# A change to a kernel

A Trainium2 kernel in raw Bass. Each change is traced through the code before it is run; then its result is given, and at the end why.

## The inputs

From the reference program:

~~~python
D_MODEL = 1024
BATCH = 1
SEQ = 512
DEPTH = 2
CHUNK = 64
Q_BLOCK = 128
N_A_LAYERS = DEPTH // 2
N_B_LAYERS = DEPTH - N_A_LAYERS
CONV_WIDTH = 31
D_FF = 4 * D_MODEL
N_HEADS = 8
QK_NOPE_DIM = 128
QK_ROPE_DIM = 64
QK_HEAD_DIM = QK_NOPE_DIM + QK_ROPE_DIM
V_HEAD_DIM = 128
Q_LORA_RANK = 384
KV_LORA_RANK = 256
ROPE_BASE = 10000.0
RMS_EPS = 1e-6
LN_EPS = 1e-5
DEPTH_2 = 1
DN_HEADS = 4
DN_HEAD_DIM = 128
DN_WIDTH = DN_HEADS * DN_HEAD_DIM
DN_QKV_WIDTH = 3 * DN_WIDTH
DN_CONV = 4
DN_CHUNK = 64
SWA_HEADS = 8
SWA_KV_HEADS = 2
SWA_HEAD_DIM = 64
SWA_GROUP = SWA_HEADS // SWA_KV_HEADS
SWA_WIDTH = SWA_HEADS * SWA_HEAD_DIM
SWA_KV_WIDTH = SWA_KV_HEADS * SWA_HEAD_DIM
WINDOW = 128
SWA_BLOCK = 128
REL_BUCKETS = 32
REL_MAX_DIST = 128
N_BRANCHES = 2
D_FF_2 = ((8 * D_MODEL // 3 + 255) // 256) * 256
D_IN = DN_QKV_WIDTH + DN_WIDTH + 2 * DN_HEADS + SWA_WIDTH + 2 * SWA_KV_WIDTH + N_BRANCHES * D_MODEL
EPS = 1e-6
_drawn_inputs = setup_inputs
def setup_inputs(seed=0):
    out = dict(first_inputs(seed))
    for name, value in second_inputs(seed + 1).items():
        if name != "x":
            out[name + "_2"] = value
    return out
def setup_inputs(seed=0):
    import zlib
    import numpy as np
    out = dict(_drawn_inputs(seed))
    spreads = {}
    factors = {'conv_b_pw1': 2.763,
     'conv_ln_b': 2.687,
     'mla_q_norm_g': 3.72,
     'attn_norm_2': 8.0,
     'dn_out_norm_2': 8.0,
     'swa_q_norm_2': 8.0,
     'swa_k_norm_2': 8.0,
     'swa_sinks_2': 200.0,
     'rel_bias_2': 23.291,
     'ffn_norm_2': 7.877}
    for name, (base, spread) in spreads.items():
        noise = np.random.default_rng([zlib.crc32(name.encode()), seed]).standard_normal(out[name].shape)
        drawn = base * np.exp(spread * noise) if base else spread * noise
        out[name] = __import__('jax').numpy.asarray(drawn.astype(out[name].dtype))
    for name, factor in factors.items():
        out[name] = (out[name] * factor).astype(out[name].dtype)
    return out
~~~

## The kernel

This version passes the check below. Parts that the changes do not touch are left out, as marked.

~~~python
import math
from contextlib import ExitStack
import concourse.bass as bass
from concourse import mybir
from concourse.alu_op_type import AluOpType as ALU
F32 = mybir.dt.float32
F32R = mybir.dt.float32r
ACT = mybir.ActivationFunctionType
AX_X = mybir.AxisListType.X
P = 128
SEQ = 512
TT = SEQ // P
D = 1024
DT = D // P
# ... lines 15 to 18 left out
PE_TAPS, POOL_TAPS = 4, 7
# ... lines 20 to 23 left out
DN_H, DN_TAPS, DN_CH = 4, 4, 64
SW_H, SW_D = 8, 64
D_FF2 = 2816
FF2_TILES = (8, 8, 6)
CW = 2048
# ... lines 29 to 32 left out
RELW = 3 * P
CONST_COLS = {}
_at = 0
for _name, _n in (("ident", P), ("ones", P), ("half_ones", P), ("inv_mask", 6 * P),
                  ("decay_mask", P), ("decay_mask_t", P), ("tri", P), ("rev", P)):
# ... lines 38 to 40 left out
COLS = {}
_at = 2
for _name, _n in (("max", 8), ("neg_max", 8), ("row_sum", 8), ("inv_sum", 8), ("sink_exp", 8),
                  ("ba", 8 * TT), ("beta", DN_H * TT), ("dt_in", DN_H * TT), ("decay", DN_H * TT),
                  ("abs_in", DN_H * TT), ("soft", DN_H * TT), ("cum", DN_H * TT), ("cum_exp", DN_H * TT),
                  ("beta_exp", DN_H * TT), ("rev_exp", DN_H * TT), ("a_log", DN_H), ("dt_bias", DN_H),
                  ("sinks", SW_H), ("a_exp", DN_H), ("state_decay", 4 * DN_H), ("rel", SW_H)):
# ... lines 48 to 52 left out
for _name, _n in (("mix_pre", 16), ("mix_post", 16), ("ffn_pre", 16), ("ffn_post", 16), ("b_pw1", 16),
                  ("b_dw", 8), ("ln_g", 8), ("ln_b", 8), ("b_pw2", 8), ("q_norm", 3), ("kv_in", 8),
                  ("kv_norm", 2), ("attn_norm", 8), ("dn_out", 1), ("ffn_norm", 8), ("swa_q", 1),
                  ("swa_k", 1), ("w_dw", 8 * TAPS), ("dn_conv", 12 * DN_TAPS)):
    VEC[_name] = _at
    _at += _n
N_VEC = _at
START, WIDTH = {}, []
for _name, _w in (("pw1", [CW] * 8), ("pw2", [CW] * 4), ("ffn_0", [CW] * 32), ("latent", [CW] * 3),
                  ("uk", [512] * 4), ("uq", [768] * 6), ("uv", [512] * 4), ("wo", [CW] * 4),
                  ("ffn_1", [CW] * 32), ("sk", [CW]), ("sq", [CW] * 2), ("sv_ba", [DT * (P + 8)]),
                  ("qkv", [CW] * 6), ("z", [CW] * 2), ("side", [1536] * 8), ("gate0", [CW] * 4),
                  ("dn", [1024] * 4),
                  ("w_out", [CW] * 4), ("ffn_2", [CW] * 30 + [1536] * 4)):
    START[_name] = len(WIDTH)
    WIDTH += _w
# ... lines 69 to 77 stand in the diff
_last = {}
for _i, (_name, _n, _r) in enumerate(STAGES):
    STAGE_NO[_name], SQUARES0[_name], READS0[_name], SQUARES[_name] = _i, _a, _b, _n
    _a += _n
    _b += _r
    _banks = (6, 7) if _name in ("swa_k0", "swa_k1", "swa_q2", "swa_q3", "dn_out1", "dn_out3") else (4, 5)
    STAT_BANKS[_name] = _banks
    ROOTS_BEFORE[_name], READS_BEFORE[_name] = _last.get(_banks, (0, 0))
# ... lines 86 to 93 stand in the diff
    found, c = [], first
    while c < last:
        n = 1
        while c + n < last and WIDTH[c + n] == WIDTH[c] and c + n not in breaks:
            n += 1
        found.append((c, n))
        c += n
    return found
def build(nc, A, out):
    ctx = ExitStack()
    with ctx:
        def sb(name, shape, dt=F32):
            return ctx.enter_context(nc.sbuf_tensor(name, shape, dt))
        def sem(name):
            return ctx.enter_context(nc.semaphore(name))
        wraw = sb("wraw", [P, 2, CW])
        whi = sb("whi", [P, 2, CW], F32R)
        wlo = sb("wlo", [P, 2, CW], F32R)
        resid = sb("resid", [P, DT, SEQ])
        xh = sb("xh", [P, DT, SEQ], F32R)
        xl = sb("xl", [P, DT, SEQ], F32R)
        hh = sb("hh", [P, DT, SEQ], F32R)
        hl = sb("hl", [P, DT, SEQ], F32R)
        Y = sb("Y", [P, DT, SEQ])
        Z = sb("Z", [P, 16, SEQ])
        E = sb("E", [P, 6, SEQ])
        SQ = sb("SQ", [P, 2, SEQ])
        NT = sb("NT", [P, 2, SEQ])
        RS = sb("RS", [P, SEQ])
# ... lines 123 to 125 left out
        ps = ctx.enter_context(nc.psum_tensor("ps", [P, 8, SEQ], F32))
# ... lines 127 to 136 left out
        ident, ones, half_ones = map(const, ("ident", "ones", "half_ones"))
        def vec(name, i=0):
            return PV[:, VEC[name] + i:VEC[name] + i + 1]
        eps_rms, eps_ln = small[:, 0:1], small[:, 1:2]
# ... lines 141 to 152 left out
        rel_scratch = nc.dram_tensor("rel_scratch", (SW_H, P, RELW), F32, kind="Internal")
        sv_tok = E[:, 4, :]
        SLOTS, UNIT0, STAT = 16, 32, 0
        UNIT_SCORE, UNIT_TURN, UNIT_OUT = (5, 4), 6, 7
# ... lines 157 to 174 left out
        HALF = SEQ // 2
        TOK = (slice(0, HALF), slice(HALF, SEQ))
        sq_half = SQ[:, :, :].rearrange("p a (h n) -> p (a h) n", n=HALF)
        presum, PRE_SUMS = NT[:, 0, :], 6
        POST = (ps[:, 4, 0:HALF], ps[:, 5, 0:HALF])
        ROWS, KK, KQ, K_TOK, V_TOK, A_TURN, W_BANK, U_BANK = 5, 2, 3, 0, 1, 5, 0, 1
        LEVEL_P, LEVEL_QR = (0, 1), (2, 3)
        WS, OUT, STATE = 4, 4, 5
        SIDE_GATE, SIDE_TERM = 6, 7
        branch_scratch = nc.dram_tensor("branch_scratch", (DT, P, SEQ), F32, kind="Internal")
        branch_pair = [E[:, 0:2, :], E[:, 2:4, :], E[:, 4:6, :], Y[:, 6:8, :]]
# ... lines 186 to 190 left out
        hi_ready, lo_ready, chunk_done = sem("hi_ready"), sem("lo_ready"), sem("chunk_done")
        pair_free = [sem("pair_free_even"), sem("pair_free_odd")]
# ... lines 193 to 196 left out
        post_sq, post_added, evac_half, half_done, post_summed, post_root, scaled, resid_half = map(
            sem, ("post_sq", "post_added", "evac_half", "half_done", "post_summed", "post_root", "scaled",
                  "resid_half"))
        pre_hi, pre_lo, q_hi, q_lo, pre_sq, pre_added, pre_summed, pre_root = map(
# ... lines 201 to 203 left out
        split_hi, split_done = sem("split_hi"), sem("split_done")
        gate_ready, taps_done, conv_ready = sem("gate_ready"), sem("taps_done"), sem("conv_ready")
        diag_ready, pe_taps_done, products_scaled, products_added = map(
            sem, ("diag_ready", "pe_taps_done", "products_scaled", "products_added"))
        mean_summed, centred = sem("mean_summed"), sem("centred")
        hidden_sq, hidden_hi, hidden_ready = map(sem, ("hidden_sq", "hidden_hi", "hidden_ready"))
        out_stored = sem("out_stored")
        tables_loaded, rows_loaded = sem("tables_loaded"), sem("rows_loaded")
        rel_summed, rel_copied, rel_stored, bias_loaded, rel_ones = map(
            sem, ("rel_summed", "rel_copied", "rel_stored", "bias_loaded", "rel_ones"))
        rotated, roped = sem("rotated"), sem("roped")
        scores_ready, max_ready, probs_ready, probs_scaled, probs_turned, probs_back, pv_done = map(
            sem, ("scores_ready", "max_ready", "probs_ready", "probs_scaled", "probs_turned", "probs_back",
                  "pv_done"))
        slot_done, slot_free, z_free, dn_sq, dn_summed, dn_root, dn_normed = map(
            sem, ("slot_done", "slot_free", "z_free", "dn_sq", "dn_summed", "dn_root", "dn_normed"))
        ba_ready, softplus_in, softplus_out, decay_ready, decay_summed, decay_exps, beta_exp_ready = map(
            sem, ("ba_ready", "softplus_in", "softplus_out", "decay_ready", "decay_summed", "decay_exps",
                  "beta_exp_ready"))
        dn_taps_done, dn_silu_ready = sem("dn_taps_done"), sem("dn_silu_ready")
        spread_ready, rows_summed, products_ready, tokens_turned = map(
            sem, ("spread_ready", "rows_summed", "products_ready", "tokens_turned"))
        row_exp_ready, diffs_ready, decays_ready, a_ready, qk_ready, qe_ready, tok_ready = map(
            sem, ("row_exp_ready", "diffs_ready", "decays_ready", "a_ready", "qk_ready", "qe_ready", "tok_ready"))
        a_turned, at_ready, level_p, level_m, level_qr, level_t, wu_ready, wu_copied = map(
            sem, ("a_turned", "at_ready", "level_p", "level_m", "level_qr", "level_t", "wu_ready", "wu_copied"))
        ws_ready, new_ready, o_ready, o_copied, state_ready = map(
            sem, ("ws_ready", "new_ready", "o_ready", "o_copied", "state_ready"))
# ... lines 232 to 237 stand in the diff
                return vec("w_dw", k * DT + 2 * h + j)
            return PV[:, bass.ds(h * 2 + (VEC["w_dw"] + k * DT + j), 1)]
        def shifted(k, j, h=0):
            t = 2 * h + j if isinstance(h, int) else h * 2 + j
            return U[:, t, k:k + SEQ] if isinstance(h, int) else U[:, bass.ds(t, 1), k:k + SEQ]
        def gated(eng, j, h=0):
            eng.wait_ge(pair_free[j % 2], h + (j // 2 + 1))
        def pair(c):
            return 2 * (c % 2)
        _p = pair(START["sv_ba"])
        sv_ba = ps[:, _p:_p + 2, 0:2 * (P + 8)].rearrange("p b (t n) -> p b t n", t=2)
        def emptied(eng, c, h=0):
            eng.wait_ge(pair_free[c % 2], h + (c // 2 + 1))
        def multiplied(eng, c, h=0):
            eng.wait_ge(chunk_done, h * 2 + (c + 1))
        def post_gain(i):
# ... lines 254 to 260 stand in the diff
            return sets
        def rs_pair(tok=slice(0, SEQ)):
# ... lines 263 to 268 stand in the diff
                p, w = c % 2, WIDTH[c]
                if c >= 2:
                    sp.wait_ge(lo_ready, h * 2 + (c - 1))
                src = A["stream"][c, :, 0:w] if isinstance(h, int) else A["stream"][bass.ds(h * 2 + c, 1), :, 0:w]
                dst = wraw[:, p, 0:w]
                if not isinstance(h, int):
                    src = src.rearrange("a p n -> p (a n)")
                sp.dma_start(dst, src).then_inc(raw_loaded[p], 16)
            sp.dma_start(K[:, 0:2 * P], A["consts"][:, 0:2 * P]).then_inc(ones_loaded, 16)
            for j in range(0, DT, 2):
                sp.dma_start(resid[:, j:j + 2, :], A["x"][:, j:j + 2, :]).then_inc(x_loaded[j // 2], 16)
            sp.dma_start(PV[:, :], A["vecs"]).then_inc(vecs_loaded, 16)
# ... lines 281 to 286 left out
            sp.dma_start(Z[:, 13:16, :], A["tables"]).then_inc(tables_loaded, 16)
            for c, n in runs(2, N_CHUNK, (START["pw2"] + 2, START["ffn_0"] + 4, START["ffn_1"] + 4)
                              + tuple(range(START["side"] + 4, START["side"] + 13))):
                if START["side"] + 4 <= c < START["side"] + 12:
                    j = c - START["side"] - 4
                    emptied(sp, START["side"] + j)
                    sp.dma_start(branch_scratch.ap()[j], RS[:, :]).then_inc(branch_stored, 16)
# ... lines 294 to 306 left out
                if c == START["ffn_1"] + 4:
                    sp.wait_ge(rel_stored, 16)
                    sp.wait_ge(resid_half, DT * (MIX1 + 1))
                    for h in range(SW_H):
                        src = bass.AP(rel_scratch, h * P * RELW + P - 1, [[RELW - 1, P], [1, 2 * P]])
# ... lines 312 to 326 left out
        def _(pool):
# ... lines 328 to 358 left out
        def _(act):
            steps = [0]
            def step(ins):
                steps[0] += 1
                ins.then_inc(act_step, 1)
                act.wait_ge(act_step, steps[0])
            def head(c, h=0):
                if isinstance(h, int) and c + 2 * h >= N_CHUNK:
                    return
                p = c % 2
                w = WIDTH[c + 2 * h] if isinstance(h, int) else CW
                act.wait_ge(raw_loaded[p], h * 16 + 16 * (c // 2 + 1))
                if c >= 2:
                    act.wait_ge(chunk_done, h * 2 + (c - 1))
                act.activation(whi[:, p, 0:w], wraw[:, p, 0:w], ACT.Copy).then_inc(hi_ready, 1)
            def square(stage, src, j=0):
                at = SQUARES0[stage] + j
                if at >= 2:
                    act.wait_ge(squares_summed, at - 1)
                act.activation(SQ[:, at % 2, :], src, ACT.Square).then_inc(squares_ready, 1)
            def root(stage, n_feat, eps):
                sums, rt = STAT_BANKS[stage]
                act.wait_ge(squares_summed, SQUARES0[stage] + SQUARES[stage])
                if READS_BEFORE[stage]:
                    act.wait_ge(root_read, READS_BEFORE[stage])
                step(act.activation(ps[:, rt, :], ps[:, sums, :], ACT.Ln, scale=1.0 / n_feat, bias=eps))
                act.activation(ps[:, rt, :], ps[:, rt, :], ACT.Exp, scale=-0.5).then_inc(root_ready, 1)
            def stats(stage, src, ready, n_feat, eps):
                for j in range(SQUARES[stage]):
# ... lines 388 to 401 stand in the diff
                    act.activation(dst(j), NT[:, (SPLIT0[name] + j) % 2, :], ACT.Copy).then_inc(split_hi, 1)
            def root_table():
                act.preload_act_table_set("natural_log_exp_and_others")
            def boundary(i):
                last = LAST[i]
                def post_square(m, half):
                    if half:
                        emptied(act, last - 3 + m)
                    else:
                        act.wait_ge(evac_half, 2 * i + m - 1)
                    s = 2 * (m - 2)
                    act.activation(sq_half[:, s:s + 2, :], Y[:, 2 * m:2 * m + 2, TOK[half]],
                                   ACT.Square).then_inc(post_sq, 1)
                def post_root_of(half):
                    act.wait_ge(post_summed, 2 * i + half + 1)
                    step(act.activation(POST[half], POST[half], ACT.Ln, scale=1.0 / D, bias=eps_rms))
                    act.activation(POST[half], POST[half], ACT.Exp, scale=-0.5).then_inc(post_root, 1)
                def high(s, j, half):
                    (name, at, hi, _), hi_sem, _, _ = pre_norms(i)[s]
                    act.wait_ge(resid_half, DT * i + DT // 2 * half + j // 2 + 1)
                    act.activation(hi[:, j, TOK[half]], resid[:, j, TOK[half]], ACT.Copy,
                                   scale=vec(name, at + j)).then_inc(hi_sem, 1)
                def pre_squares(half):
                    for m in range(DT // 2):
                        act.wait_ge(resid_half, DT * i + DT // 2 * half + m + 1)
# ... lines 427 to 462 left out
            def pre_root_of(i):
                act.wait_ge(pre_summed, i + 1)
                sums = ps[:, PRE_SUMS, :]
                step(act.activation(sums, sums, ACT.Ln, scale=1.0 / D, bias=eps_rms))
                act.activation(RS[:, :], sums, ACT.Exp, scale=-0.5).then_inc(pre_root, 1)
                if i == FFN1:
                    act.activation(ps[:, ROOT, :], sums, ACT.Exp, scale=-0.5).then_inc(root_ready, 1)
# ... lines 470 to 482 left out
            c0 = START["pw1"]
            with act.Fori(0, 4) as h:
                for j in range(2):
# ... lines 486 to 494 left out
                    for i in range(POOL_TAPS):
# ... lines 496 to 498 left out
                        act.activation(product[i].unsqueeze(1), shifted(PE_TAPS + i, j, h), ACT.Copy,
                                       scale=tap(PE_TAPS + i, j, h)).then_inc(products_scaled, 1)
# ... lines 501 to 504 left out
            base = SPLIT0["ln"]
            for j in range(DT):
# ... lines 507 to 509 left out
                step(act.activation(NT[:, (base + j) % 2, :], Y[:, j, :], ACT.Silu,
                                    scale=vec("ln_g", j), bias=vec("ln_b", j)))
                act.activation(hh[:, j, :], NT[:, (base + j) % 2, :], ACT.Copy).then_inc(split_hi, 1)
            root_table()
            c0 = START["pw2"]
            boundary(MIX0)
            def ffn(layer):
                c0 = START[f"ffn_{layer}"]
# ... lines 518 to 634 left out
            def unit_exps(u):
# ... lines 636 to 639 left out
                for h in range(2):
                    at = ps[:, UNIT_SCORE[u % 2], h * 2 * P:h * 2 * P + unit_keys(u)]
# ... lines 642 to 718 left out
            for t in range(TT):
# ... lines 720 to 744 left out
                act.activation(vb_u[par], ps[:, U_BANK, :], ACT.Copy).then_inc(wu_copied, 1)
# ... lines 746 to 749 left out
            def merge_gates(m):
                c = START["gate0"] + m
                multiplied(act, c)
                act.activation(Z[:, 4 + 2 * m:6 + 2 * m, :], ps[:, pair(c):pair(c) + 2, :],
                               ACT.Sigmoid).then_inc(pair_free[c % 2], 1)
                head(c + 2)
            act.wait_ge(o_copied, 2 * TT)
            base = SPLIT0["dn"]
            for m in range(2):
                for i in (2 * m, 2 * m + 1):
                    square(f"dn_out{i}", Z[:, i, :])
                merge_gates(m)
                root_table()
                for i in (2 * m, 2 * m + 1):
                    root(f"dn_out{i}", P, eps_rms)
                for i in (2 * m, 2 * m + 1):
                    act.wait_ge(gated_ready, i + 1)
                    act.activation(hh[:, 4 + i, :], NT[:, (base + i) % 2, :], ACT.Copy).then_inc(split_hi, 1)
# ... lines 768 to 799 stand in the diff
            def step(ins):
                steps[0] += 1
                ins.then_inc(dve_step, 1)
                dve.wait_ge(dve_step, steps[0])
            def take_root(stage):
                dve.wait_ge(root_ready, STAGE_NO[stage] + 1)
            def norm_split(name, src, gain, hi, lo, n=8, between=None):
                take_root(name)
                base = SPLIT0[name]
                def rest(j):
                    dve.wait_ge(split_hi, base + j + 1)
                    dve.tensor_tensor(lo(j), NT[:, (base + j) % 2, :], hi(j), ALU.subtract).then_inc(split_done, 1)
                for j in range(n):
                    if between:
                        between(j)
                    if base + j >= 2:
                        dve.wait_ge(split_done, base + j - 1)
                    dve.scalar_tensor_tensor(out=NT[:, (base + j) % 2, :], in0=src(j), scalar=gain(j),
                                             in1=ps[:, ROOT, :], op0=ALU.mult, op1=ALU.mult).then_inc(root_read, 1)
                    if j:
                        rest(j - 1)
                rest(n - 1)
            def boundary(i, full, evacuate):
                last = LAST[i]
# ... lines 824 to 830 left out
                def scale(j, half):
                    dve.scalar_tensor_tensor(out=Y[:, j, TOK[half]], in0=Y[:, j, TOK[half]], scalar=post_gain(i)(j),
                                             in1=POST[half], op0=ALU.mult, op1=ALU.mult).then_inc(scaled, 1)
                def add(m, half):
# ... lines 835 to 837 left out
                def low(s, j, half):
                    (name, at, hi, lo), hi_sem, lo_sem, base = pre_norms(i)[s]
                    dve.wait_ge(hi_sem, base + DT * half + j + 1)
                    dve.scalar_tensor_tensor(out=lo[:, j, TOK[half]], in0=resid[:, j, TOK[half]], scalar=vec(name, at + j),
                                             in1=hi[:, j, TOK[half]], op0=ALU.mult,
                                             op1=ALU.subtract).then_inc(lo_sem, 1)
                def weights_low(c):
                    p, w = c % 2, WIDTH[c]
                    dve.wait_ge(hi_ready, c + 1)
                    dve.wait_ge(lo_ready, c)
                    multiplied(dve, c - 2)
                    dve.tensor_tensor(wlo[:, p, 0:w], wraw[:, p, 0:w], whi[:, p, 0:w],
                                      ALU.subtract).then_inc(lo_ready, 1)
# ... lines 851 to 928 left out
            def gate(j, h=0):
                dve.wait_ge(gate_ready, h * 2 + (j + 1))
                at = j % 2
# ... lines 932 to 984 left out
                    dve.tensor_tensor(hl[:, j - 2, :], NT[:, (SPLIT0["ln"] + j - 2) % 2, :], hh[:, j - 2, :],
                                      ALU.subtract).then_inc(split_done, 1)
# ... lines 987 to 1235 left out
            def spread_decay(t):
                k0 = COLS["decay"][0] + DN_H * t
# ... lines 1238 to 1269 left out
            for t in range(TT):
                par = t % 2
                tok = slice(t * P, (t + 1) * P)
# ... lines 1273 to 1284 left out
                c0 = COLS["state_decay"][0] + 8 * par
# ... lines 1286 to 1302 left out
                for lv in range(6):
                    mask = const("inv_mask")[:, lv * P:(lv + 1) * P].unsqueeze(1).to_broadcast([P, 2, P])
                    for g in range(2):
                        hs = slice(g * HALF, (g + 1) * HALF)
                        if lv:
                            dve.wait_ge(level_p, 10 * t + 2 * lv + g - 1)
                            src = ps[:, LEVEL_P[g], 0:HALF]
                        else:
                            src = a_mat[:, hs]
# ... lines 1312 to 1340 left out
            base = SPLIT0["dn"]
            def gated_rest(i):
                dve.wait_ge(split_hi, base + i + 1)
                dve.tensor_tensor(hl[:, 4 + i, :], NT[:, (base + i) % 2, :], hh[:, 4 + i, :],
                                  ALU.subtract).then_inc(split_done, 1)
            for i in range(DN_H):
                take_root(f"dn_out{i}")
                dve.scalar_tensor_tensor(out=Z[:, i, :], in0=Z[:, i, :], scalar=vec("dn_out"),
                                         in1=ps[:, STAT_BANKS[f"dn_out{i}"][1], :],
                                         op0=ALU.mult, op1=ALU.mult).then_inc(root_read, 1)
                dve.wait_ge(root_read, READS0[f"dn_out{i}"] + 1)
                dve.wait_ge(split_done, base + i - 1)
                dve.tensor_tensor(NT[:, (base + i) % 2, :], Z[:, i, :], Z[:, 12 + i, :],
                                  ALU.mult).then_inc(gated_ready, 1)
# ... lines 1355 to 1404 stand in the diff
                n, base = SQUARES[stage], SQUARES0[stage]
                tiles = tiles or range(n)
                if ROOTS_BEFORE[stage] and tiles[0] == 0:
                    pe.wait_ge(root_ready, ROOTS_BEFORE[stage])
                for j in tiles:
# ... lines 1410 to 1422 stand in the diff
                    pe.wait_ge(pair_free[c % 2], h + c // 2)
            def passes(hi, lo, whi_, wlo_):
                return ((whi_, hi), (whi_, lo), (wlo_, hi))
            def project(c, hi, lo, h=0, k_tiles=DT, k0=0, need=None, second=None, second_need=None,
                        paired=True, midway=None, hooks={}):
                start_chunk(c, h)
                p = c % 2
                order = ([(n, k) for k in range(k_tiles) for n in range(2)] if need and paired else
                         [(n, k) for n in range(2) for k in range(k_tiles)])
                for n, k in order:
                    if midway and (n, k) == (1, 0):
                        midway()
                    if (n, k) in hooks:
                        hooks[(n, k)]()
                    if n and second:
                        hi, lo = second
                    if need and n == 0:
                        need(k)
                    if second_need and n == 1:
                        second_need(k)
                    w = slice(k * 2 * P + n * P, k * 2 * P + (n + 1) * P)
                    for q, (wt, xt) in enumerate(passes(hi, lo, whi, wlo)):
                        ins = pe.matmul(ps[:, 2 * p + n, :], wt[:, p, w], xt[:, k0 + k, :],
                                        start=k == 0 and q == 0, stop=k == k_tiles - 1 and q == 2)
                ins.then_inc(chunk_done, 1)
            def project_half(c, half, hi, lo, need=None, second=None, second_need=None, midway=None):
                if half == 0:
                    start_chunk(c)
                p = c % 2
                order = ([(n, k) for k in range(DT) for n in range(2)] if need and not second else
                         [(n, k) for n in range(2) for k in range(DT)])
                for n, k in order:
                    if midway and (n, k) == midway[0]:
                        midway[1]()
                    if n and second:
                        hi, lo = second
                    if need and n == 0:
                        need(k)
                    if second_need and n == 1:
                        second_need(k)
                    w = slice(k * 2 * P + n * P, k * 2 * P + (n + 1) * P)
                    for q, (wt, xt) in enumerate(passes(hi, lo, whi, wlo)):
                        ins = pe.matmul(half_bank(c, half)[:, n, :], wt[:, p, w], xt[:, k, TOK[half]],
                                        start=(n, k, q) == (0, 0, 0), stop=(n, k, q) == (1, DT - 1, 2))
                if half:
                    ins.then_inc(chunk_done, 1)
                elif c in LAST or c + 1 in LAST:
                    ins.then_inc(half_done, 1)
# ... lines 1471 to 1480 left out
            def boundary(i, hi, lo):
                last = LAST[i]
                sets = pre_norms(i)
                def need(s, half):
                    _, _, lo_sem, base = sets[s]
# ... lines 1486 to 1490 left out
                hi, lo = sets[0][0][2:]
                two = i == FFN0
                def pre_sums():
                    pe.wait_ge(pre_added, 2 * i + 2)
                    pe.matmul(ps[:, PRE_SUMS, :], ones, Z[:, 0, :], start=True, stop=True).then_inc(pre_summed, 1)
                for half in range(2):
                    project_half(last + 1, half, hi, lo, need=need(0, half),
                                 midway=((0, 4), lambda: post_sums(i, 1, (3, 4))) if half == 0 else None)
                    project_half(last + 2, half, hi, lo, second=sets[1][0][2:] if two else None,
                                 second_need=need(1, half) if two else None,
                                 midway=((1, 4 if two else 0), pre_sums) if half else None)
            def operand(name):
                return lambda k: pe.wait_ge(split_done, SPLIT0[name] + k + 1)
# ... lines 1504 to 1520 left out
            c0 = START["pw1"]
            project(c0, xh, xl, need=operand("mix0_pre"))
            project(c0 + 1, xh, xl)
            def taps(j, h=0, more=0):
                at = j % 2
# ... lines 1526 to 1759 left out
            def side(n):
                for i in range(side_at[0], side_at[0] + n):
                    j, r = i // 36, i % 36
                    c, p = START["side"] + j, (START["side"] + j) % 2
                    if r < 24:
# ... lines 1765 to 1768 left out
                        k, w0, bank, last, k0 = r // 3, 0, SIDE_GATE, 23, 0
                        hi, lo = xh, xl
                    else:
# ... lines 1772 to 1775 left out
                        k, w0, bank, last, k0 = r // 3 - 8, 1024, SIDE_TERM, 35, 4
                        hi, lo = hh, hl
# ... lines 1778 to 1814 left out
            for t in range(TT):
                par = t % 2
                tok = slice(t * P, (t + 1) * P)
# ... lines 1818 to 1878 left out
                for h, hp in heads:
                    if h % 2 == 0:
                        pe.wait_ge(level_t, 12 * t + 11 + h // 2)
                    up = slice(HALF + h % 2 * P, HALF + (h % 2 + 1) * P)
                    pe.matmul(ps[:, W_BANK, hp], kbe_w[par][:, hp], inverse[h // 2][:, up], start=True, stop=True)
                    ins = pe.matmul(ps[:, U_BANK, hp], inverse[h // 2][:, up], vb_u[par][:, hp], start=True, stop=True)
                ins.then_inc(wu_ready, 1)
            w_state(2 * TT - 2)
            c = START["gate0"]
            project(c, xh, xl, hooks={(0, 4): lambda: chunk_out(2 * TT - 2), (1, 0): lambda: w_state(2 * TT - 1),
                                      (1, 4): lambda: chunk_out(2 * TT - 1)})
            pe.wait_ge(state_ready, 2 * TT)
            for m in range(2):
                project(c + m + 1, xh, xl)
                for i in (2 * m, 2 * m + 1):
                    stats(f"dn_out{i}")
# ... lines 1895 to 1914 stand in the diff
    stream = np.zeros((N_CHUNK, P, CW), np.float32)
    def put(c, w):
        k, n = w.shape[0] // P, w.shape[1]
        stream[c, :, 0:k * n] = w.reshape(k, P, n).transpose(1, 0, 2).reshape(P, k * n)
    def beside(*parts):
        return np.concatenate(parts, axis=1)
    c = START["pw1"]
    w = a["conv_w_pw1"][0]
    for j in range(8):
        put(c + j, beside(w[:, j * P:(j + 1) * P], w[:, D + j * P:D + (j + 1) * P]))
    for name, w, n in (("pw2", a["conv_w_pw2"][0], 4), ("wo", a["mla_w_o"][0], 4), ("w_out", a["w_out_2"][0], 4),
# ... lines 1926 to 1949 left out
    k0, k1 = w[:, 2568:2632], w[:, 2632:2696]
# ... lines 1951 to 2001 left out
    half = ROPE // 2
# ... lines 2003 to 2021 left out
def kernel(**inputs):
# ... lines 2023 to 2027 left out
    A = {n: nc.dram_tensor(n, v.shape, F32, kind="ExternalInput").ap() for n, v in arrays.items()}
# ... lines 2029 to 2032 left out
~~~

## The check

Each version is built for the chip and then run in the instruction-level simulator with its race detector on. The run must end, and the outputs must be finite and agree with the reference within bounds. A version can fail by a data race, a semaphore race, a deadlock, NaN or inf, wrong values, a read of memory that it has not written, or a refusal by the build. The simulator fills memory that was never written with NaN and refuses most reads of bytes that still belong to an earlier tile. The race detector takes semaphore waits and drains, with what follows from them, as order. Queue order serves between TensorE's matmuls and transposes, except in the row-tile case below; on another engine it does not order a compute instruction's write after an earlier compute instruction's read, whatever the distance. It also counts as data races, when nothing orders them, two engines on one PSUM bank and 32-partition quadrant, reads included; two matmuls from different row tiles of one tiling mode into one bank and quadrant; and two Pool instructions in which different Q7 cores both read or both write the same 16 partitions, the cores being counted from each operand's start partition. A wait on an engine's compute instruction covers its earlier compute instructions. Most reads of SBUF or PSUM bytes last written under another tensor's name are refused, padding included.

## Change 1, to the kernel above

~~~diff
--- before.py
+++ after.py
@@ -69,9 +69,9 @@
 N_CHUNK = len(WIDTH)
 STAGES = ([("mix0_pre", 8, 8), ("ln", 8, 8), ("kv", 2, 2), ("q", 3, 3), ("attn2", 0, 8)]
           + [(f"swa_{n}", 1, 1) for n in ("k0", "q0", "k1", "q1", "q2", "q3")]
-          + [(f"dn_out{i}", 1, 1) for i in range(4)] + [("ffn2_pre", 8, 8)])
-MIX0, FFN0, MIX1, FFN1 = range(4)
-LAST = (START["ffn_0"] - 1, START["latent"] - 1, START["ffn_1"] - 1, START["sk"] - 1)
+          + [(f"dn_out{i}", 1, 1) for i in range(4)])
+MIX0, FFN0, MIX1, FFN1, OUT = range(5)
+LAST = (START["ffn_0"] - 1, START["latent"] - 1, START["ffn_1"] - 1, START["sk"] - 1, START["ffn_2"] - 1)
 BY_DVE = {c + i for c in LAST for i in range(3)}
 STAGE_NO, SQUARES0, READS0, SQUARES, STAT_BANKS, ROOTS_BEFORE, READS_BEFORE = {}, {}, {}, {}, {}, {}, {}
 _a = _b = 0
@@ -86,8 +86,7 @@
     _last[_banks] = (_i + 1, _b)
 SPLIT0 = {}
 _a = 0
-for _name, _n in (("mix0_pre", 8), ("ln", 8), ("kv", 2), ("q", 3), ("heads", 8), ("attn2", 8), ("swa", 4), ("dn", 4),
-                  ("merged", 8), ("ffn2_pre", 8)):
+for _name, _n in (("mix0_pre", 8), ("ln", 8), ("kv", 2), ("q", 3), ("heads", 8), ("attn2", 8), ("swa", 4), ("dn", 4)):
     SPLIT0[_name] = _a
     _a += _n
 def runs(first, last, breaks=()):
@@ -232,6 +231,7 @@
         gated_ready, merged_ready, side_gate, side_clamped, side_gated, branch_stored, branch_loaded = map(
             sem, ("gated_ready", "merged_ready", "side_gate", "side_clamped", "side_gated", "branch_stored",
                   "branch_loaded"))
+        merged_hi, gate_scaled, hidden_raw = map(sem, ("merged_hi", "gate_scaled", "hidden_raw"))
         block = ctx.enter_context(nc.Block())
         def tap(k, j, h=0):
             if isinstance(h, int):
@@ -254,7 +254,8 @@
             name, at = (("mix_post", 0), ("ffn_post", 0), ("mix_post", DT), ("ffn_post", DT))[i]
             return lambda j: vec(name, at + j)
         def pre_norms(i):
-            first = (("ffn_pre", 0, xh, xl), ("kv_in", 0, xh, xl), ("ffn_pre", DT, xh, xl), ("attn_norm", 0, hh, hl))[i]
+            first = (("ffn_pre", 0, xh, xl), ("kv_in", 0, xh, xl), ("ffn_pre", DT, xh, xl), ("attn_norm", 0, hh, hl),
+                     ("ffn_norm", 0, xh, xl))[i]
             sets = [(first, pre_hi, pre_lo, 2 * DT * i)]
             if i == FFN0:
                 sets.append((("mix_pre", DT, hh, hl), q_hi, q_lo, 0))
@@ -263,6 +264,18 @@
             return RS[:, tok].unsqueeze(1).to_broadcast([P, 2, tok.stop - tok.start])
         def half_bank(c, half):
             return ps[:, pair(c) + half, :].rearrange("p (n t) -> p n t", n=2)
+        def gate_and_value(c):
+            banks = ps[:, pair(c):pair(c) + 2, :]
+            if c < START["ffn_2"] + 2:
+                return banks[:, :, 0:HALF], banks[:, :, HALF:SEQ]
+            return banks[:, 0:1, :], banks[:, 1:2, :]
+        def in_form(c, t):
+            return t.rearrange("p (a n) -> p a n", n=HALF if c < START["ffn_2"] + 2 else SEQ)
+        def gated_blocks():
+            c0, k0 = START["ffn_2"], 0
+            for n in FF2_TILES:
+                yield c0, n, k0
+                c0, k0 = c0 + n + 4, k0 + n
         @block.sync
         def _(sp):
             def load(c, h=0):
@@ -388,14 +401,6 @@
                     ready(j)
                     square(stage, src(j), j)
                 root(stage, n_feat, eps)
-            def square_pair(stage, src, c, m):
-                if m < 3:
-                    head(c + 2)
-                emptied(act, c)
-                for j in (2 * m, 2 * m + 1):
-                    square(stage, src[:, j, :], j)
-                if m == 3:
-                    head(c + 2)
             def split_heads(name, dst, n=8, j0=0):
                 for j in range(j0, j0 + n):
                     act.wait_ge(root_read, READS0[name] + j + 1)
@@ -768,32 +773,63 @@
             merge_gates(2)
             merge_gates(3)
             for m in range(4):
-                multiplied(act, START["dn"] + m)
-                head(START["dn"] + m + 2)
+                c = START["dn"] + m
+                multiplied(act, c)
+                if m < 3:
+                    head(c + 2)
                 act.wait_ge(merged_ready, m + 1)
-                for j in (2 * m, 2 * m + 1):
-                    act.activation(xh[:, j, :], Y[:, j, :], ACT.Copy).then_inc(split_hi, 1)
+                act.activation(xh[:, 2 * m:2 * m + 2, :], ps[:, pair(c):pair(c) + 2, :], ACT.Copy).then_inc(merged_hi, 1)
+                if m == 3:
+                    head(c + 2)
             root_table()
-            for m in range(4):
-                multiplied(act, START["w_out"] + m)
-                square_pair("ffn2_pre", resid, START["w_out"] + m, m)
-            root("ffn2_pre", D, eps_rms)
-            split_heads("ffn2_pre", lambda j: xh[:, j, :])
-            def gated_block(c0, n, b=0):
+            def out_boundary():
+                last = LAST[OUT]
+                (name, at, hi, _), hi_sem, _, _ = pre_norms(OUT)[0]
+                def added(m, half):
+                    if m < 2 or half:
+                        emptied(act, last - 3 + m)
+                    else:
+                        act.wait_ge(resid_half, DT * OUT + m - 1)
+                def high(j, half):
+                    added(j // 2, half)
+                    act.activation(hi[:, j, TOK[half]], resid[:, j, TOK[half]], ACT.Copy,
+                                   scale=vec(name, at + j)).then_inc(hi_sem, 1)
+                def pre_square(m, tok):
+                    act.activation(Z[:, 2 * m:2 * m + 2, tok], resid[:, 2 * m:2 * m + 2, tok],
+                                   ACT.Square).then_inc(pre_sq, 1)
+                for m in range(2):
+                    head(last - 1 + m)
+                    added(m, 0)
+                    pre_square(m, slice(0, SEQ))
+                added(2, 0)
+                pre_square(2, TOK[0])
+                act.wait_ge(half_done, 2 * OUT + 2)
+                for j in range(DT):
+                    high(j, 0)
+                pre_square(3, TOK[0])
+                head(last + 1)
+                added(2, 1)
+                pre_square(2, TOK[1])
+                head(last + 2)
+                for j in range(DT):
+                    high(j, 1)
+                pre_square(3, TOK[1])
+            out_boundary()
+            head(START["ffn_2"] + 2)
+            pre_root_of(OUT)
+            for c0, n, k0 in gated_blocks():
                 for j in range(n):
                     c = c0 + j
-                    p = c % 2
-                    multiplied(act, c, b * 6)
-                    act.activation(Z[:, p, :], ps[:, 2 * p, :], ACT.Silu).then_inc(gate_ready, 1)
-                    head(c + 2, b * 6)
-                    emptied(act, c, b * 6)
-                    act.activation(hh[:, j, :], Z[:, 2 + p, :], ACT.Copy).then_inc(hidden_hi, 1)
+                    gate, value = gate_and_value(c)
+                    act.wait_ge(gate_scaled, k0 + j + 1)
+                    act.activation(gate, gate, ACT.Silu).then_inc(gate_ready, 1)
+                    if c > START["ffn_2"]:
+                        head(c + 2)
+                    act.wait_ge(hidden_raw, k0 + j + 1)
+                    act.activation(in_form(c, hh[:, j, :]), value, ACT.Copy).then_inc(hidden_hi, 1)
                 for j in range(n, n + 4):
-                    multiplied(act, c0 + j, b * 6)
-                    head(c0 + j + 2, b * 6)
-            with act.Fori(0, 2) as b:
-                gated_block(START["ffn_2"], 8, b)
-            gated_block(START["ffn_2"] + 24, FF2_TILES[2])
+                    multiplied(act, c0 + j)
+                    head(c0 + j + 2)
         @block.vector
         def _(dve):
             steps = [0]
@@ -1355,50 +1391,83 @@
                 if i:
                     gated_rest(i - 1)
             gated_rest(DN_H - 1)
-            def merged_low(m):
-                for j in (2 * m, 2 * m + 1):
-                    dve.wait_ge(split_hi, SPLIT0["merged"] + j + 1)
-                    dve.tensor_tensor(xl[:, j, :], Y[:, j, :], xh[:, j, :], ALU.subtract).then_inc(split_done, 1)
             for m in range(4):
                 c = START["dn"] + m
-                z = Z[:, 4 + 2 * m:6 + 2 * m, :]
+                term, p = ps[:, pair(c):pair(c) + 2, :], c % 2
                 emptied(dve, START["gate0"] + m)
                 multiplied(dve, c)
-                dve.tensor_tensor(z, ps[:, pair(c):pair(c) + 2, :], z, ALU.mult).then_inc(pair_free[c % 2], 1)
-                emptied(dve, c)
+                step(dve.tensor_tensor(term, term, Z[:, 4 + 2 * m:6 + 2 * m, :], ALU.mult))
                 dve.wait_ge(branch_loaded, 16 * (DT // 2))
-                dve.tensor_tensor(Y[:, 2 * m:2 * m + 2, :], z, branch_pair[m], ALU.add).then_inc(merged_ready, 1)
-                if m:
-                    merged_low(m - 1)
-            merged_low(3)
-            def add_output(c, m, h=0):
-                multiplied(dve, c, h)
+                dve.tensor_tensor(term, term, branch_pair[m], ALU.add).then_inc(merged_ready, 1)
+                dve.wait_ge(merged_hi, m + 1)
+                dve.tensor_tensor(xl[:, 2 * m:2 * m + 2, :], term, xh[:, 2 * m:2 * m + 2, :],
+                                  ALU.subtract).then_inc(pair_free[p], 1)
+            def add_output(c, m):
+                multiplied(dve, c)
                 r = resid[:, 2 * m:2 * m + 2, :]
                 dve.tensor_tensor(r, r, ps[:, pair(c):pair(c) + 2, :], ALU.add).then_inc(pair_free[c % 2], 1)
-            for m in range(4):
-                add_output(START["w_out"] + m, m)
-            for m in range(4):
-                emptied(dve, START["w_out"] + m)
-            norm_split("ffn2_pre", lambda j: resid[:, j, :], lambda j: vec("ffn_norm", j),
-                       lambda j: xh[:, j, :], lambda j: xl[:, j, :])
-            def gated_block(c0, n, b=0, base=0):
+            def out_boundary():
+                last = LAST[OUT]
+                (name, at, hi, lo), hi_sem, lo_sem, base = pre_norms(OUT)[0]
+                def weights_low(c):
+                    p, w = c % 2, WIDTH[c]
+                    dve.wait_ge(hi_ready, c + 1)
+                    dve.wait_ge(lo_ready, c)
+                    multiplied(dve, c - 2)
+                    dve.tensor_tensor(wlo[:, p, 0:w], wraw[:, p, 0:w], whi[:, p, 0:w],
+                                      ALU.subtract).then_inc(lo_ready, 1)
+                def add_half(m, half):
+                    c = last - 3 + m
+                    if half:
+                        multiplied(dve, c)
+                    else:
+                        dve.wait_ge(half_done, 2 * OUT + m - 1)
+                    r = resid[:, 2 * m:2 * m + 2, TOK[half]]
+                    dve.tensor_tensor(r, r, half_bank(c, half), ALU.add).then_inc(
+                        pair_free[c % 2] if half else resid_half, 1)
+                def low(j, half):
+                    dve.wait_ge(hi_sem, base + DT * half + j + 1)
+                    dve.scalar_tensor_tensor(out=lo[:, j, TOK[half]], in0=resid[:, j, TOK[half]], scalar=vec(name, at + j),
+                                             in1=hi[:, j, TOK[half]], op0=ALU.mult,
+                                             op1=ALU.subtract).then_inc(lo_sem, 1)
+                add_output(last - 3, 0)
+                add_output(last - 2, 1)
+                weights_low(last)
+                add_half(2, 0)
+                add_half(3, 0)
+                for j in range(DT):
+                    low(j, 0)
+                add_half(2, 1)
+                weights_low(last + 1)
+                add_half(3, 1)
+                weights_low(last + 2)
+                for j in range(DT):
+                    low(j, 1)
+                for half in range(2):
+                    dve.wait_ge(pre_sq, DT * OUT + 4 + 2 * half)
+                    for n in (4, 2, 1):
+                        ins = dve.tensor_tensor(Z[:, 0:n, TOK[half]], Z[:, 0:n, TOK[half]], Z[:, n:2 * n, TOK[half]],
+                                                ALU.add)
+                        if n > 1:
+                            step(ins)
+                    ins.then_inc(pre_added, 1)
+            out_boundary()
+            dve.wait_ge(pre_root, OUT + 1)
+            for c0, n, k0 in gated_blocks():
                 for j in range(n):
                     c = c0 + j
-                    p = c % 2
-                    dve.wait_ge(gate_ready, b * 8 + (8 + base + j + 1))
-                    dve.tensor_tensor(Z[:, 2 + p, :], ps[:, 2 * p + 1, :], Z[:, p, :],
-                                      ALU.mult).then_inc(pair_free[p], 1)
-                    dve.wait_ge(hidden_hi, b * 8 + (base + j + 1))
-                    dve.tensor_tensor(hl[:, j, :], Z[:, 2 + p, :], hh[:, j, :], ALU.subtract).then_inc(hidden_ready, 1)
+                    gate, value = gate_and_value(c)
+                    root, scaled_value = in_form(c, RS[:, :]), in_form(c, Z[:, 2 + c % 2, :])
+                    multiplied(dve, c)
+                    dve.tensor_tensor(gate, gate, root, ALU.mult)
+                    dve.tensor_tensor(scaled_value, value, root, ALU.mult).then_inc(gate_scaled, 1)
+                    dve.wait_ge(gate_ready, DT + k0 + j + 1)
+                    dve.tensor_tensor(value, scaled_value, gate, ALU.mult).then_inc(hidden_raw, 1)
+                    dve.wait_ge(hidden_hi, k0 + j + 1)
+                    dve.tensor_tensor(in_form(c, hl[:, j, :]), value, in_form(c, hh[:, j, :]),
+                                      ALU.subtract).then_inc(pair_free[c % 2], 1)
                 for m in range(4):
-                    c = c0 + n + m
-                    multiplied(dve, c, b * 6)
-                    r = resid[:, 2 * m:2 * m + 2, :]
-                    dve.tensor_tensor(r, r, ps[:, pair(c):pair(c) + 2, :], ALU.add).then_inc(pair_free[c % 2], 1)
-            dve.wait_ge(split_done, SPLIT0["ffn2_pre"] + DT)
-            with dve.Fori(0, 2) as b:
-                gated_block(START["ffn_2"], 8, b)
-            gated_block(START["ffn_2"] + 24, FF2_TILES[2], 0, 16)
+                    add_output(c0 + n + m, m)
         @block.tensor
         def _(pe):
             def stats(stage, weights=ones, tiles=None):
@@ -1410,13 +1479,6 @@
                     pe.wait_ge(squares_ready, base + j + 1)
                     pe.matmul(ps[:, STAT_BANKS[stage][0], :], weights, SQ[:, (base + j) % 2, :], start=j == 0,
                               stop=j == n - 1).then_inc(squares_summed, 1)
-            def post_stats(stage, m):
-                if m < 3 and m:
-                    stats(stage, tiles=range(2 * m - 2, 2 * m))
-                if m == 3:
-                    stats(stage, tiles=range(6, DT))
-            def late_stats(stage, m):
-                return (lambda: stats(stage, tiles=range(4, 6))) if m == 3 else None
             def start_chunk(c, h=0):
                 pe.wait_ge(lo_ready, h * 2 + (c + 1))
                 if c >= 2:
@@ -1895,20 +1957,25 @@
             project(c + 3, xh, xl)
             for m in range(4):
                 project(START["dn"] + m, hh, hl, k_tiles=4, k0=4, need=operand("dn") if m == 0 else None)
-            for m in range(4):
-                project(START["w_out"] + m, xh, xl, need=operand("merged") if m == 0 else None,
-                        midway=late_stats("ffn2_pre", m))
-                post_stats("ffn2_pre", m)
-            pe.wait_ge(split_done, SPLIT0["ffn2_pre"] + 1)
-            def gated_block(c0, n, b=0, base=0):
-                for j in range(n):
-                    project(c0 + j, xh, xl, b * 6, need=operand("ffn2_pre") if j == 0 and base == 0 else None)
+            c = START["w_out"]
+            project(c, xh, xl, need=lambda k: emptied(pe, START["dn"] + k // 2))
+            project(c + 1, xh, xl)
+            project_half(c + 2, 0, xh, xl)
+            project_half(c + 3, 0, xh, xl)
+            project_half(c + 2, 1, xh, xl)
+            project_half(c + 3, 1, xh, xl)
+            def pre_sums():
+                pe.wait_ge(pre_added, 2 * OUT + 2)
+                pe.matmul(ps[:, PRE_SUMS, :], ones, Z[:, 0, :], start=True, stop=True).then_inc(pre_summed, 1)
+            _, _, lo_sem, base = pre_norms(OUT)[0]
+            for half in range(2):
+                project_half(c + 4, half, xh, xl, need=lambda k: pe.wait_ge(lo_sem, base + DT * half + k + 1))
+                project_half(c + 5, half, xh, xl, midway=((1, 0), pre_sums) if half else None)
+            for c0, n, k0 in gated_blocks():
+                for j in range(0 if k0 else 2, n):
+                    project(c0 + j, xh, xl)
                 for m in range(4):
-                    project(c0 + n + m, hh, hl, b * 6, k_tiles=n, need=(lambda k: pe.wait_ge(
-                        hidden_ready, b * 8 + (32 + base + k + 1))) if m == 0 else None)
-            with pe.Fori(0, 2) as b:
-                gated_block(START["ffn_2"], 8, b)
-            gated_block(START["ffn_2"] + 24, FF2_TILES[2], 0, 16)
+                    project(c0 + n + m, hh, hl, k_tiles=n, need=(lambda k: emptied(pe, c0 + k)) if m == 0 else None)
 def pack(inputs):
     import numpy as np
     a = {n: np.asarray(v) for n, v in inputs.items()}
~~~

### Trace

1. Inventory of hunks, in order.
 - Tables: the `ffn2_pre` stage and the `merged`/`ffn2_pre` splits go. `OUT` is the fifth boundary and LAST gains `START["ffn_2"] - 1`.
 - Semaphores: `merged_hi`, `gate_scaled`, `hidden_raw` are added.
 - `pre_norms` gains a fifth row (`ffn_norm`, xh, xl). New helpers are `gate_and_value`, `in_form`, `gated_blocks`.
 - ScalarE: `square_pair` goes. The dn loop copies PSUM to xh, and `out_boundary`, `pre_root_of(OUT)` and an unrolled gated loop follow.
 - VectorE: the merge happens in PSUM, then `out_boundary` and a gated loop using RS.
 - TensorE: `post_stats` and `late_stats` go. The last two w_out chunks and the first two ffn_2 chunks use halves, and `pre_sums` writes bank 6.

2. Chunk numbers, summed from WIDTH: side 109, gate0 117, dn 121, w_out 125, ffn_2 129, total 163. LAST[OUT] = 128, so `last - 3 + m` is 125..128 and BY_DVE gains 128, 129, 130. `gated_blocks` gives (129,8,0), (141,8,8), (153,6,16), ending at 163 as N_CHUNK requires.

3. Name check: `build` has `WS, OUT, STATE = 4, 4, 5`, which shadows the module's OUT in every nested function. The module value is also 4, so each `2 * OUT` and `LAST[OUT]` is the intended number. No damage.

4. Counter bases. Each earlier boundary adds 8 to `resid_half`, 2 to `half_done`, 16 to `pre_hi`/`pre_lo`, 8 to `pre_sq`, 2 to `pre_added` and 1 to `pre_summed`, judging by the visible formulas (some increments are left out).
 - At OUT, `resid_half` 33 and 34 come from `add_half(2,0)` and `add_half(3,0)`, and `added` waits for 32+m-1 = 33, 34.
 - `half_done` 9 and 10 come from chunks 127 and 128 (`c + 1 in LAST`, `c in LAST`).
 - `pre_sq`: two full squares and two half-0 squares give 36, then two give 38. The waits are 36 and 38. All agree.

5. dn merge, m=0, c=121, banks 2,3. VectorE multiplies in place under `step`, adds `branch_pair`, and increments `merged_ready`. Each instruction has one PSUM input, as the Trainium skill's PSUM page demands. ScalarE reads the banks only after `merged_ready`, and VectorE returns after `merged_hi`, so no bank is shared at one time. `pair_free[1]` rises once per chunk, after the subtract. TensorE's `emptied(pe, START["dn"] + k // 2)` therefore covers xl, and xh through `merged_hi`. Old readers of xh are gate0 chunks, finished before `multiplied(act, 121)`.

6. Could the later freeing of chunk 121 deadlock against the branch loads? VectorE now needs `branch_loaded` 64 before freeing it. The load lines are left out. The printed loads themselves wait on `lo_ready`, and reaching load 124 needs only chunk 122's low weights, hence chunk 120 done. Nothing printed makes the loads depend on 121 being emptied.

7. Head order on ScalarE: gates give 119..122, dn gives 123, 124, 125, then 126. `out_boundary` gives 127, 128, 129, 130, then 131 explicitly. In the loop 129 skips its head and 130 gives 132. The sequence has no gap and no repeat, so `hi_ready` counts hold.

8. Boundary cycle check.
 - VectorE `weights_low(128)` needs head(128), which needs chunk 126 done and, before it on ScalarE, `emptied(125)`, supplied by `add_output(last - 3, 0)`.
 - TensorE 127 half 0 and 128 half 0 then run. `add_half` 2 and 3 follow, ScalarE `high` half 0 runs, and VectorE `low` follows.
 - `weights_low(129)` needs head(129), which needs chunk 127 done. ScalarE's next wait, `emptied(127)`, is met by `add_half(2,1)`, issued earlier.
 - head(130) needs chunk 128 done, and comes before `high` half 1. `add_half(3,1)` precedes `weights_low(130)`. No cycle appears. Pool's handling of 131 is left out.

9. Do the highs overwrite xh while TensorE reads it? Half 0 is guarded by `half_done` 10, after every first-half read through 128. Half 1 at j=0 checks only `emptied(125)`, which looks thin. However `head(last + 2)` just before it waits `chunk_done` >= 129, so chunk 128's second half is done. TensorE on 129 half 0 reads only TOK[0]. Ordered.

10. Banks in the halves: 127 half 0 is bank 2, half 1 bank 3; 128 uses 0 and 1. VectorE reads bank 2 while TensorE writes bank 0 or 3. TensorE 129 starts after `pair_free` for 127. Each bank's single `start` at (0,0,0) clears its bits; n=1's first write overwrites, as the PSUM page describes.

11. Squares go to Z[0:8]. Z[0:4] was last read for `gated_ready`, which ScalarE waited on; Z[4:8] was read by the multiplies behind `merged_ready`. Tree sums use `step` between n=4, 2, 1. `pre_sums` reads Z[:,0] after `pre_added` 10 and writes bank 6. Its last ScalarE reader, dn_out3's Ln, precedes the squares on that queue. RS is written after `pre_summed` 5; its earlier store to DRAM precedes `branch_loaded` (the SP lines are left out, but the loads return that stored data).

12. Gated loop, c=129. Halves lie in banks 2 and 3 with gate in columns 0:256 and value in 256:512; `banks[:, :, 0:HALF]` and the `(a n)` form with n=256 both index token half first, so [128,2,256] shapes match RS. From c=131 the shapes are [128,1,512].
 - VectorE scales gate, writes scaled_value, increments `gate_scaled`; the wait covers the gate multiply too. ScalarE runs Silu while VectorE waits for `gate_ready` 9.
 - VectorE overwrites value, which it read earlier. Is that write-after-read ordered? The read increments `gate_scaled`, ScalarE waits for it and then increments `gate_ready`, which VectorE waits on. Closed transitively.
 - ScalarE copies to hh under `hidden_raw`, and VectorE waits `hidden_hi` before the subtract. No simultaneous bank use.
 - Z[2:4] were last read under `step` in the n=2 add, and afterwards each slot's previous read lies behind `hidden_hi`.

13. Middle and last trips. c=137: head(137) was issued at c=135, and its hidden operands wait `emptied(129+k)`. Block two rewrites hh after ScalarE waited `multiplied` through 140, and hl after VectorE's add_outputs did. Block three: n=6, width 1536 = 6*256; `gate_ready` ends at 8+22 = 30. Heads past 162 return early. resid adds across blocks are ordered through `pair_free` and later `chunk_done`.

14. Arithmetic: the RMS root depends on the token only, so multiplying both gate and value columns by RS after the matmul equals normalising before it. `ffn_norm` is applied in high and low. `ones` sums the eight squared tiles, Ln has scale 1/1024, Exp -0.5. Every value stays finite as before.

15. Weighing. No printed line leaves an access open. The riskiest new access is the half-1 write to xh, closed by head(130)'s `chunk_done` wait, next to the in-PSUM overwrite of value closed by `gate_ready`. Residual doubt lies in unprinted Pool and SP lines. The forecast is a pass.

Verdict before the run: it passes the check (chance of passing: 82 in 100).

### Result

The version passed the check. It also gave the right result on a Trainium2 chip.

## Why change 1 passed

A near version deadlocked:

~~~text
DeadlockException: Deadlock detected!
simulate(): machine quiescent with 6 timeline(s) still parked — deadlock:
  Core 0: ACT waits for DVE, DVE waits for ACT.
  The program has branches, so an instruction said to be still to come may never run.
  Core 0: ACT is stuck at I-2905 (Activation, kernel.py:798): resid_half (Sem127) is 32 and must be >= 33. DVE I-6041 (TensorTensor, kernel.py:1427) would add 1, but comes 2 instructions after I-6038, where DVE is stuck; 1 more instruction would add to it.
[cut]
~~~

From that version to this one:

~~~diff
--- before.py
+++ after.py
@@ -799,6 +799,5 @@
                                    ACT.Square).then_inc(pre_sq, 1)
                 for m in range(2):
-                    if m:
-                        head(last - 1 + m)
+                    head(last - 1 + m)
                     added(m, 0)
                     pre_square(m, slice(0, SEQ))
~~~

The version holds because ScalarE heads every chunk exactly once, in order. The rule comes from the code: `hi_ready` is a bare count, and VectorE's `weights_low(c)` waits for `hi_ready` at `c + 1`, so one skipped `head` leaves every later count one short.

With `last` = 128, the dn loop ends at `head(126)`. In `out_boundary`, the unconditional `head(last - 1 + m)` then issues 127 and 128, so `hi_ready` reaches 129 and `weights_low(last)` can pass.

The near version put that line under `if m:`. Chunk 127 was never headed, and `head(128)` raised `hi_ready` only to 128. ScalarE went on to `added(2, 0)`, which waits for `resid_half` at 8·4 + 1 = 33. The message shows 32 there. On VectorE, `add_half(2, 0)` supplies 33 but stands behind `weights_low(last)`, so the stuck I-6038 is likely its `hi_ready` wait for 129 and I-6041 likely that add. ScalarE's next `head` lies behind its own wait, so the two engines wait on each other, as "ACT waits for DVE, DVE waits for ACT" says.

In the passing version 129 arrives before `added(1, 0)`, and `resid_half` 33 follows once chunk 127's first half is done.

The trace in hindsight. Step 7 decided it: it lists the heads 119 to 132 with no gap or repeat, including 127, the one the near version lacked. Step 8 then follows `weights_low(128)` through `head(128)` to `add_half`. Steps 4, 6, 8 and 11 rest partly on left-out lines: earlier increments of the counters, the place of the branch loads, Pool's low weights and the order of the branch loads after the stores of RS (the store itself is printed). The pass settles for this program the doubts about the branch loads and Pool's chunk 131, and the correct chip result agrees.

To carry over. When a boundary is rebuilt around chunk counters, list every `head` call by chunk number across the seam, and check that, where the engine awaiting the last count is also due to release the issuer's next wait behind its own, the issuer raises that count before that wait.
